# Rework of the block matrix product's piece order and early result hand-off, plus zero-padded query tiles for differential attention

A Trainium2 kernel in Tile, reviewed for correctness before it was run.

## The reference

~~~python
import math
import jax, jax.numpy as jnp
from jax import lax
import numpy as np
D_MODEL = 2048
BATCH = 1
SEQ = 256
DEPTH = 2
HEAD_DIM = 128
MOBA_HEADS = 6
DIFF_HEADS = 6
SGU_GROUPS = 4
SGU_GROUP_DIM = HEAD_DIM
MOBA_WIDTH = MOBA_HEADS * HEAD_DIM
DIFF_WIDTH = DIFF_HEADS * HEAD_DIM
SGU_WIDTH = SGU_GROUPS * SGU_GROUP_DIM
DIFF_QK_DIM = HEAD_DIM // 2
MOBA_BLOCK = 256
MOBA_TOPK = 3
MOBA_Q_CHUNK = 64
ATTN_Q_BLOCK = 128
SGU_CHUNK = 128
D_FF = 4 * D_MODEL
ROPE_THETA = 10000.0
EPS = 1e-6
IN_WIDTH = 3 * MOBA_WIDTH + 3 * DIFF_WIDTH + 2 * SGU_WIDTH
IN_SPLITS = [MOBA_WIDTH, 2 * MOBA_WIDTH, 3 * MOBA_WIDTH,
             3 * MOBA_WIDTH + DIFF_WIDTH, 3 * MOBA_WIDTH + 2 * DIFF_WIDTH,
             3 * MOBA_WIDTH + 3 * DIFF_WIDTH, 3 * MOBA_WIDTH + 3 * DIFF_WIDTH + SGU_WIDTH]
kernel_name = 'hybrid_moba_diffattn_gmlp_trunk'
def rms_norm(x, g):
    xf = x.astype(jnp.float32)
    y = xf * lax.rsqrt(jnp.mean(xf * xf, axis=-1, keepdims=True) + EPS)
    return (y * g.astype(jnp.float32)).astype(x.dtype)
def rope_tables(seq, dim):
    inv = 1.0 / (ROPE_THETA ** (jnp.arange(0, dim, 2, dtype=jnp.float32) / dim))
    ang = jnp.arange(seq, dtype=jnp.float32)[:, None] * inv[None, :]
    return jnp.cos(ang), jnp.sin(ang)
def apply_rope(x, cos, sin):
    half = x.shape[-1] // 2
    bshape = (1, x.shape[1]) + (1,) * (x.ndim - 3) + (half,)
    c = cos.reshape(bshape)
    s = sin.reshape(bshape)
    xf = x.astype(jnp.float32)
    x1, x2 = xf[..., :half], xf[..., half:]
    return jnp.concatenate([x1 * c - x2 * s, x2 * c + x1 * s], axis=-1).astype(x.dtype)
def moba_attention(q, k, v, cos, sin):
    B, S, H, Dh = q.shape
    q = apply_rope(q, cos, sin)
    k = apply_rope(k, cos, sin)
    n_blk = -(-S // MOBA_BLOCK)
    s_pad = n_blk * MOBA_BLOCK
    pad = ((0, 0), (0, 0), (0, s_pad - S), (0, 0))
    q = jnp.pad(q.transpose(0, 2, 1, 3), pad)
    k = jnp.pad(k.transpose(0, 2, 1, 3), pad)
    v = jnp.pad(v.transpose(0, 2, 1, 3), pad)
    kb = k.reshape(B, H, n_blk, MOBA_BLOCK, Dh)
    vb = v.reshape(B, H, n_blk, MOBA_BLOCK, Dh)
    k_mean = jnp.mean(kb.astype(jnp.float32), axis=3)
    scale = Dh ** -0.5
    k_sel = min(MOBA_TOPK, n_blk)
    n_chunks = s_pad // MOBA_Q_CHUNK
    qc = q.reshape(B, H, n_chunks, MOBA_Q_CHUNK, Dh).transpose(2, 0, 1, 3, 4)
    bi = jnp.arange(B)[:, None, None, None]
    hi = jnp.arange(H)[None, :, None, None]
    blk_ids = jnp.arange(n_blk)
    def chunk_fn(args):
        q_c, c = args
        q_start = c * MOBA_Q_CHUNK
        own = q_start // MOBA_BLOCK
        gate = jnp.einsum('bhqd,bhnd->bhqn', q_c.astype(jnp.float32), k_mean)
        gate = jnp.where(blk_ids[None, None, None, :] < own, gate, -jnp.inf)
        _, sel = lax.top_k(gate, k_sel)
        sel_valid = jnp.arange(k_sel) < own
        k_g = kb[bi, hi, sel]
        v_g = vb[bi, hi, sel]
        s_sel = jnp.einsum('bhqd,bhqkld->bhqkl', q_c, k_g).astype(jnp.float32) * scale
        s_sel = jnp.where(sel_valid[None, None, None, :, None], s_sel, -jnp.inf)
        s_sel = s_sel.reshape(B, H, MOBA_Q_CHUNK, k_sel * MOBA_BLOCK)
        k_own = lax.dynamic_slice_in_dim(kb, own, 1, axis=2)[:, :, 0]
        v_own = lax.dynamic_slice_in_dim(vb, own, 1, axis=2)[:, :, 0]
        s_own = jnp.einsum('bhqd,bhld->bhql', q_c, k_own).astype(jnp.float32) * scale
        q_pos = q_start + jnp.arange(MOBA_Q_CHUNK)
        k_pos = own * MOBA_BLOCK + jnp.arange(MOBA_BLOCK)
        s_own = jnp.where(k_pos[None, :] <= q_pos[:, None], s_own, -jnp.inf)
        p = jax.nn.softmax(jnp.concatenate([s_sel, s_own], axis=-1), axis=-1).astype(v.dtype)
        p_sel = p[..., :k_sel * MOBA_BLOCK].reshape(B, H, MOBA_Q_CHUNK, k_sel, MOBA_BLOCK)
        p_own = p[..., k_sel * MOBA_BLOCK:]
        return (jnp.einsum('bhqkl,bhqkld->bhqd', p_sel, v_g)
                + jnp.einsum('bhql,bhld->bhqd', p_own, v_own))
    out = lax.map(chunk_fn, (qc, jnp.arange(n_chunks)))
    out = out.transpose(1, 2, 0, 3, 4).reshape(B, H, s_pad, Dh)[:, :, :S]
    return out.transpose(0, 2, 1, 3)
def diff_attention(q, k, v, lam_params, subln_g, lambda_init, cos, sin):
    B, S, H, _, dq = q.shape
    q = apply_rope(q, cos, sin)
    k = apply_rope(k, cos, sin)
    lp = lam_params.astype(jnp.float32)
    lam = jnp.exp(jnp.sum(lp[0] * lp[1])) - jnp.exp(jnp.sum(lp[2] * lp[3])) + lambda_init
    scale = dq ** -0.5
    nqb = S // ATTN_Q_BLOCK
    qb = q.reshape(B, nqb, ATTN_Q_BLOCK, H, 2, dq).transpose(1, 0, 2, 3, 4, 5)
    k_pos = jnp.arange(S)
    def block_fn(args):
        q_blk, i = args
        s = jnp.einsum('bqhcd,bkhcd->bhcqk', q_blk, k).astype(jnp.float32) * scale
        q_pos = i * ATTN_Q_BLOCK + jnp.arange(ATTN_Q_BLOCK)
        s = jnp.where(k_pos[None, :] <= q_pos[:, None], s, -jnp.inf)
        p = jax.nn.softmax(s, axis=-1)
        a = p[:, :, 0] - lam * p[:, :, 1]
        return jnp.einsum('bhqk,bkhd->bqhd', a.astype(v.dtype), v)
    o = lax.map(block_fn, (qb, jnp.arange(nqb)))
    o = o.transpose(1, 0, 2, 3, 4).reshape(B, S, H, v.shape[-1])
    return rms_norm(o, subln_g) * (1.0 - lambda_init)
def spatial_gating(u, v, ln_g, ln_b, w_s, b_s):
    B, S, G, C = v.shape
    vf = v.astype(jnp.float32)
    mu = jnp.mean(vf, axis=-1, keepdims=True)
    var = jnp.mean(jnp.square(vf - mu), axis=-1, keepdims=True)
    vn = ((vf - mu) * lax.rsqrt(var + EPS) * ln_g.astype(jnp.float32) + ln_b.astype(jnp.float32)).astype(v.dtype)
    nc = S // SGU_CHUNK
    vn = vn.reshape(B, nc, SGU_CHUNK, G, C)
    tri = jnp.tril(jnp.ones((SGU_CHUNK, SGU_CHUNK), dtype=bool))
    w = jnp.where(tri[None], w_s, jnp.zeros_like(w_s))
    mixed = jnp.einsum('gts,bnsgc->bntgc', w, vn) + b_s.T[None, None, :, :, None]
    return u * mixed.reshape(B, S, G, C)
def setup_inputs(seed: int = 0) -> dict:
    key = jax.random.key(seed)
    ks = jax.random.split(key, 14)
    f32 = jnp.float32
    def nrm(k, shape, scale):
        return jax.random.normal(k, shape, f32) * scale
    return {
        'x': nrm(ks[0], (BATCH, SEQ, D_MODEL), 1.0),
        'attn_norm_g': 1.0 + nrm(ks[1], (DEPTH, D_MODEL), 0.02),
        'w_in': nrm(ks[2], (DEPTH, D_MODEL, IN_WIDTH), D_MODEL ** -0.5),
        'diff_lambda': nrm(ks[3], (DEPTH, 4, DIFF_QK_DIM), 0.1),
        'diff_subln_g': 1.0 + nrm(ks[4], (DEPTH, HEAD_DIM), 0.02),
        'sgu_ln_g': 1.0 + nrm(ks[5], (DEPTH, SGU_GROUPS, SGU_GROUP_DIM), 0.02),
        'sgu_ln_b': nrm(ks[6], (DEPTH, SGU_GROUPS, SGU_GROUP_DIM), 0.02),
        'sgu_w': nrm(ks[7], (DEPTH, SGU_GROUPS, SGU_CHUNK, SGU_CHUNK), SGU_CHUNK ** -0.5),
        'sgu_b': 1.0 + nrm(ks[8], (DEPTH, SGU_GROUPS, SGU_CHUNK), 0.1),
        'w_out': nrm(ks[9], (DEPTH, D_MODEL, D_MODEL), D_MODEL ** -0.5),
        'mlp_norm_g': 1.0 + nrm(ks[10], (DEPTH, D_MODEL), 0.02),
        'w_mlp_in': nrm(ks[11], (DEPTH, D_MODEL, D_FF), D_MODEL ** -0.5),
        'w_mlp_out': nrm(ks[12], (DEPTH, D_FF, D_MODEL), D_FF ** -0.5),
        'final_norm_g': 1.0 + nrm(ks[13], (D_MODEL,), 0.02),
    }
def reference(x, attn_norm_g, w_in, diff_lambda, diff_subln_g, sgu_ln_g, sgu_ln_b,
              sgu_w, sgu_b, w_out, mlp_norm_g, w_mlp_in, w_mlp_out, final_norm_g):
    B, S, _ = x.shape
    cos_m, sin_m = rope_tables(S, HEAD_DIM)
    cos_d, sin_d = rope_tables(S, DIFF_QK_DIM)
    for l in range(DEPTH):
        lambda_init = 0.8 - 0.6 * math.exp(-0.3 * l)
        h = rms_norm(x, attn_norm_g[l])
        proj = h @ w_in[l]
        mq, mk, mv, dq, dk, dv, su, sv = jnp.split(proj, IN_SPLITS, axis=-1)
        moba_o = moba_attention(mq.reshape(B, S, MOBA_HEADS, HEAD_DIM),
                                mk.reshape(B, S, MOBA_HEADS, HEAD_DIM),
                                mv.reshape(B, S, MOBA_HEADS, HEAD_DIM), cos_m, sin_m)
        diff_o = diff_attention(dq.reshape(B, S, DIFF_HEADS, 2, DIFF_QK_DIM),
                                dk.reshape(B, S, DIFF_HEADS, 2, DIFF_QK_DIM),
                                dv.reshape(B, S, DIFF_HEADS, HEAD_DIM),
                                diff_lambda[l], diff_subln_g[l], lambda_init, cos_d, sin_d)
        sgu_o = spatial_gating(jax.nn.gelu(su).reshape(B, S, SGU_GROUPS, SGU_GROUP_DIM),
                               jax.nn.gelu(sv).reshape(B, S, SGU_GROUPS, SGU_GROUP_DIM),
                               sgu_ln_g[l], sgu_ln_b[l], sgu_w[l], sgu_b[l])
        mix = jnp.concatenate([moba_o.reshape(B, S, MOBA_WIDTH),
                               diff_o.reshape(B, S, DIFF_WIDTH),
                               sgu_o.reshape(B, S, SGU_WIDTH)], axis=-1)
        x = x + mix @ w_out[l]
        h = rms_norm(x, mlp_norm_g[l])
        x = x + jnp.square(jax.nn.relu(h @ w_mlp_in[l])) @ w_mlp_out[l]
    return rms_norm(x, final_norm_g)
_drawn_inputs = setup_inputs
def setup_inputs(seed=0):
    import zlib
    import numpy as np
    out = dict(_drawn_inputs(seed))
    spreads = {}
    factors = {'diff_lambda': 2.804,
     'diff_subln_g': 5.573,
     'sgu_ln_g': 29.594,
     'sgu_ln_b': 29.069,
     'final_norm_g': 7.801,
     'sgu_b': 4.146,
     'mlp_norm_g': 4.787}
    for name, (base, spread) in spreads.items():
        noise = np.random.default_rng([zlib.crc32(name.encode()), seed]).standard_normal(out[name].shape)
        drawn = base * np.exp(spread * noise) if base else spread * noise
        out[name] = __import__('jax').numpy.asarray(drawn.astype(out[name].dtype))
    for name, factor in factors.items():
        out[name] = (out[name] * factor).astype(out[name].dtype)
    return out
~~~

## The kernel before

This version passed the check below.

~~~python
import math
from collections import deque
from contextlib import ExitStack
import concourse.bass as bass
import concourse.tile as tile
from concourse import mybir
from concourse._compat import with_exitstack
F32 = mybir.dt.float32
F32R = mybir.dt.float32r
AF = mybir.ActivationFunctionType
ALU = mybir.AluOpType
AX = mybir.AxisListType
PSUM = bass.MemoryType.PSUM
P = 128
D = 2048
S = 256
KT = D // P
DEPTH = 2
FF = 4 * D
EPS = 1e-6
GELU_C = 0.7978845608028654
GELU_A = 0.044715
MASKED = -3.0e38
GW = 512
NG = D // GW
FCH = 4
WARM = 2
SP = 4
C_ATT, C_MLP, C_SUB = 0, DEPTH * KT, 2 * DEPTH * KT
C_SGB = C_SUB + DEPTH
NCOLS = C_SGB + 4 * DEPTH
MQ, MK, MV, DQ, DK, DV, SU, SV = 0, 6, 12, 18, 24, 30, 36, 40
@with_exitstack
def trunk(ctx: ExitStack, tc: tile.TileContext, x_in, xT, w_in, w_out, w_mlp_in, w_mlp_out,
          cols, sgu_wT, ln_g, ln_b, fin_g, lam, rope, mask, ident, out):
    nc = tc.nc
    V, A, G, T = nc.vector, nc.scalar, nc.gpsimd, nc.tensor
    cpool = ctx.enter_context(tc.tile_pool(name="cpool", bufs=1))
    raws = ctx.enter_context(tc.tile_pool(name="raws", bufs=3))
    whl = ctx.enter_context(tc.tile_pool(name="whl", bufs=4))
    acts = ctx.enter_context(tc.tile_pool(name="acts", bufs=16))
    tmp = ctx.enter_context(tc.tile_pool(name="tmp", bufs=8))
    small = ctx.enter_context(tc.tile_pool(name="small", bufs=4))
    psg = ctx.enter_context(tc.tile_pool(name="psg", bufs=4, space=PSUM))
    psa = ctx.enter_context(tc.tile_pool(name="psa", bufs=2, space=PSUM))
    stage = {}
    def t1(name):
        return stage["att"].tile([P, S], F32, tag="t1", name=name, bufs=4)
    def t15(name):
        return stage["att"].tile([P, 384], F32, tag="t15", name=name, bufs=4)
    def t2(name):
        return tmp.tile([P, GW], F32, tag="t2", name=name, bufs=4)
    def bank(name, tag="m"):
        return psa.tile([P, GW], F32, tag=tag, name=name)
    xt = [cpool.tile([P, D], F32, name=f"xt{t}") for t in range(2)]
    colt = cpool.tile([P, NCOLS], F32, name="colt")
    nc.scalar.dma_start(colt, cols)
    warm = t2("warm")
    V.memset(warm, 0.0)
    mhalf = cpool.tile([P, 8], F32, name="mhalf")
    G.memset(mhalf, -0.5)
    A.activation(small.tile([P, 8], F32, tag="rs", name="table", bufs=1), mhalf, AF.Copy)
    pw = bank("pw")
    for i in range(WARM):
        T.matmul(pw, lhsT=warm[:, :P], rhs=warm, start=True, stop=True)
    idt = cpool.tile([P, P], F32, name="idt")
    def col(c):
        return colt[:, c:c + 1]
    def pair(name):
        return acts.tile([P, 2, 2 * S], F32R, tag="act", name=name)
    def split(dst, src, gcol=None):
        hi, lo = dst[..., :S], dst[..., S:]
        if gcol is None:
            A.activation(hi, src, AF.Copy)
            V.tensor_tensor(lo, src, hi.bitcast(F32), op=ALU.subtract)
        else:
            A.activation(hi, src, AF.Copy, scale=gcol)
            V.scalar_tensor_tensor(lo, src, gcol, hi.bitcast(F32), op0=ALU.mult, op1=ALU.subtract)
    def load(w, kts, c0, name):
        raw = raws.tile([P, len(kts), GW], F32, tag="raw", name=f"raw_{name}")
        i = 0
        while i < len(kts):
            j = i
            while j + 1 < len(kts) and kts[j + 1] == kts[j] + 1:
                j += 1
            nc.sync.dma_start(raw[:, i:j + 1, :],
                              w[kts[i] * P:(kts[j] + 1) * P, c0:c0 + GW].rearrange("(k p) c -> p k c", p=P))
            i = j + 1
        return raw
    def halves(raw, n, name):
        parts = []
        for i in range(0, n, 2):
            m = min(2, n - i)
            hi = whl.tile([P, m, GW], F32R, tag="hi", name=f"hi_{name}_{i}")
            lo = whl.tile([P, m, GW], F32R, tag="lo", name=f"lo_{name}_{i}")
            A.activation(hi, raw[:, i:i + m, :], AF.Copy)
            V.tensor_tensor(lo, raw[:, i:i + m, :], hi.bitcast(F32), op=ALU.subtract)
            parts += [(hi[:, k, :], lo[:, k, :]) for k in range(m)]
        return parts
    pending = deque()
    def pump(window=2):
        if not pending:
            return
        g = pending.popleft()
        if next(g, "done") != "done":
            pending.insert(min(window - 1, len(pending)), g)
    def drain():
        while pending:
            pump()
    def gemm(w, order, c0, lhs, name, sizes=(4, 4, 4, 4), before=None):
        ps = [psg.tile([P, GW], F32, tag="g", name=f"pg{t}_{name}") for t in range(2)]
        i = 0
        for size in sizes:
            ks = order[i:i + size]
            if before:
                before(ks)
            for k, (hi, lo) in zip(ks, halves(load(w, ks, c0, f"{name}_{i}"), len(ks), f"{name}_{i}")):
                a, j = lhs[k]
                first, last = i == 0, i == len(order) - 1
                i += 1
                for t in range(2):
                    ah, al = a[:, j, t * P:(t + 1) * P], a[:, j, S + t * P:S + (t + 1) * P]
                    T.matmul(ps[t], lhsT=ah, rhs=hi, start=first, stop=False)
                    T.matmul(ps[t], lhsT=al, rhs=hi, start=False, stop=False)
                    T.matmul(ps[t], lhsT=ah, rhs=lo, start=False, stop=last)
                pump()
        return ps
    def product(ps, lhs, parts, start=False):
        for j, (hi, lo) in enumerate(parts):
            ah, al = lhs(j)
            first, last = start and j == 0, j == len(parts) - 1
            T.matmul(ps, lhsT=ah, rhs=hi, start=first, stop=False, skip_group_check=True)
            T.matmul(ps, lhsT=al, rhs=hi, start=False, stop=False, skip_group_check=True)
            T.matmul(ps, lhsT=ah, rhs=lo, start=False, stop=last, skip_group_check=True)
            if j % 2:
                pump()
    def gemm7(w, c0, lhs, sums, rest, keep, name, moved=False):
        def rawb(two, half):
            t = stage["mlp"].tile([P, SP, GW], F32, tag="rawb", name=f"rb{two}{half}_{name}", bufs=3)
            src = w[:2 * SP * P, c0 + half * GW:c0 + (half + 1) * GW].rearrange("(k two p) c -> two p k c", two=2, p=P)
            nc.sync.dma_start(t, src[two])
            return t
        def direct(k, t):
            def get(j):
                a, h = lhs[2 * j + k]
                return a[:, h, t * P:(t + 1) * P], a[:, h, S + t * P:S + (t + 1) * P]
            return get
        def summed(i):
            def get(j):
                e = sums[j]
                return e[:, 0, i], e[:, 1, i]
            return get
        def add(dst, src):
            V.tensor_tensor(dst, dst, src, op=ALU.add)
        px, py, pz, pw = (psg.tile([P, GW], F32, tag="g", name=f"p{c}_{name}") for c in "xyzw")
        raw = {}
        def plain(half, i):
            if i % 2 == 0:
                raw[half] = load(w, rest[2 * i:2 * i + 4], c0 + half * GW, f"{name}{half}{i}")
            ks = rest[2 * i:2 * i + 2]
            for k, (hi, lo) in zip(ks, halves(raw[half][:, i % 2 * 2:i % 2 * 2 + 2, :], 2, f"{name}{half}{i}")):
                a, h = lhs[k]
                for t, ps in enumerate(((pz, px), (py, pw))[half]):
                    ah, al = a[:, h, t * P:(t + 1) * P], a[:, h, S + t * P:S + (t + 1) * P]
                    first, last = k == rest[0] and t == half, k == ks[-1]
                    T.matmul(ps, lhsT=ah, rhs=hi, start=first, stop=False, skip_group_check=True)
                    T.matmul(ps, lhsT=al, rhs=hi, start=False, stop=False, skip_group_check=True)
                    T.matmul(ps, lhsT=ah, rhs=lo, start=False, stop=last, skip_group_check=True)
                pump()
        b11, b12 = rawb(0, 0), rawb(0, 1)
        product(px, direct(0, 0), halves(b11, SP, f"b11{name}"), start=True)
        add(b11, b12)
        keep("s1", px)
        b22 = rawb(1, 1)
        product(py, direct(0, 1), halves(b11, SP, f"t1{name}"), start=True)
        add(b11, b22)
        keep("s5", py)
        if moved:
            G.dma_start(b12, b22, accum_op=ALU.add)
        plain(1, 0)
        plain(1, 1)
        product(px, summed(0), halves(b11, SP, f"t2{name}"))
        keep("v2", px)
        plain(1, 2)
        product(py, summed(1), halves(b22, SP, f"b22{name}"))
        if not moved:
            add(b12, b22)
        plain(1, 3)
        product(px, summed(2), halves(b12, SP, f"t3{name}"))
        b21 = rawb(1, 0)
        keep("v3", px)
        plain(0, 0)
        add(b11, b21)
        plain(0, 1)
        product(px, direct(1, 1), halves(b11, SP, f"t4{name}"))
        plain(0, 2)
        product(pz, direct(1, 0), halves(b21, SP, f"b21{name}"))
        plain(0, 3)
        return [[pz, py], [px, pw]]
    def turned(src, c, name, tag="m"):
        pT = bank(f"pT_{name}", tag).rearrange("p (k s) -> p k s", k=2)
        for k in range(2):
            for t in range(2):
                T.transpose(pT[:, k, t * P:(t + 1) * P], src[t][:, c + k * P:c + (k + 1) * P], idt)
        return pT
    def turn(dst, src, c, k0, name, gain=None, sums=None):
        for i in range(0, GW // P, 2):
            pT = turned(src, c + i * P, f"{name}{i}", "s" if i else "m")
            d = pair(f"{name}{i}")
            if sums is not None and (k0 + i) // 2 < SP:
                a = stage["mlp"].tile([P, 2, S], F32, tag="a", name=f"a_{name}{i}", bufs=1)
                if gain is None:
                    A.activation(a, pT, AF.Copy)
                else:
                    for j in range(2):
                        A.activation(a[:, j], pT[:, j], AF.Copy, scale=col(gain + k0 + i + j))
                b = stage["mlp"].tile([P, 3, P], F32, tag="b", name=f"b_{name}{i}", bufs=1)
                a11, a21, a12, a22 = a[:, 0, :P], a[:, 0, P:], a[:, 1, :P], a[:, 1, P:]
                V.tensor_tensor(b[:, 2], a11, a21, op=ALU.subtract)
                V.tensor_tensor(a21, a21, a22, op=ALU.subtract)
                V.tensor_tensor(b[:, 0], a21, a11, op=ALU.subtract)
                V.tensor_tensor(b[:, 1], a12, b[:, 0], op=ALU.add)
                split(d, a)
                e = stage["mlp"].tile([P, 2, 3, P], F32R, tag="e", name=f"e_{name}{i}", bufs=2 * SP)
                A.activation(e[:, 0], b, AF.Copy)
                V.tensor_tensor(e[:, 1], b, e[:, 0].bitcast(F32), op=ALU.subtract)
                sums[(k0 + i) // 2] = e
            elif gain is None:
                split(d, pT)
            else:
                for j in range(2):
                    split(d[:, j], pT[:, j], col(gain + k0 + i + j))
            for j in range(2):
                dst[k0 + i + j] = (d, j)
            yield
    def sums(name):
        return small.tile([P, 2, NG], F32, tag="ss", name=f"ss_{name}", bufs=3)
    def square_sum(ss, t, g, name):
        A.activation(t2(f"sq_{name}{t}{g}"), xt[t][:, g * GW:(g + 1) * GW], AF.Square, accum_out=ss[:, t, g:g + 1])
    def rstd(ss, name):
        rc = small.tile([P, 2], F32, tag="rc", name=f"rc_{name}", bufs=3)
        V.reduce_sum(rc, ss, axis=AX.X)
        V.tensor_scalar(rc, rc, 1.0 / D, EPS, op0=ALU.mult, op1=ALU.add)
        G.tensor_tensor(rc, rc, mhalf[:, :2], op=ALU.pow)
        return rc
    def gelu2(z, u):
        A.activation(u, z, AF.Square, scale=math.sqrt(GELU_A))
        V.scalar_tensor_tensor(u, u, 1.0, z, op0=ALU.add, op1=ALU.mult)
        A.activation(u, u, AF.Tanh, scale=GELU_C)
        V.scalar_tensor_tensor(z, u, 1.0, z, op0=ALU.add, op1=ALU.mult)
    def bcast(src, n, name, tag):
        t = stage["att"].tile([P, n], F32, tag=tag, name=name, bufs=1)
        nc.sync.dma_start(t, src.partition_broadcast(P))
        return t
    xa = [None] * KT
    def load_x(ks):
        n = len(ks)
        x0 = acts.tile([P, 4, S], F32, tag="act", name=f"x0_{ks[0]}")
        nc.sync.dma_start(x0[:, :n, :], xT[:, ks[0]:ks[0] + n, :])
        d = None
        for i, k in enumerate(ks):
            if d is None or k % 2 == 0:
                d = pair(f"xa0_{k}")
            split(d[:, k % 2], x0[:, i, :], col(C_ATT + k))
            xa[k] = (d, k % 2)
    def load_xt(ks):
        t, h = divmod(ks[0] // 4, 2)
        nc.sync.dma_start(xt[t][:, h * 2 * GW:(h + 1) * 2 * GW],
                          x_in[t * P:(t + 1) * P, h * 2 * GW:(h + 1) * 2 * GW])
    ss_a = None
    for l in range(DEPTH):
        lam_init = 0.8 - 0.6 * math.exp(-0.3 * l)
        wi, wo, w1, w2 = w_in[l], w_out[l], w_mlp_in[l], w_mlp_out[l]
        allk = list(range(KT))
        close_att = ExitStack()
        att = stage["att"] = close_att.enter_context(tc.tile_pool(name=f"att{l}", bufs=8))
        ropet = att.tile([P, 2, 4, 64], F32, name=f"ropet{l}", tag="rope", bufs=1)
        maskt = att.tile([P, 2 * P], F32, name=f"maskt{l}", tag="mask", bufs=1)
        if l == 0:
            psv = gemm(wi, allk, SV * P, xa, "sv0", sizes=(2, 2, 4, 4, 4), before=load_x)
            ps8 = gemm(wi, allk, 8 * GW, xa, "wi08", before=load_xt)
            nc.sync.dma_start(idt, ident)
            ss_a = sums("a0")
            for t in range(2):
                for g in range(NG):
                    square_sum(ss_a, t, g, "a0")
        else:
            psv = gemm(wi, allk, SV * P, xa, f"sv{l}")
            ps8 = gemm(wi, allk, 8 * GW, xa, f"wi{l}8")
        drain()
        nc.sync.dma_start(maskt, mask)
        nc.sync.dma_start(ropet, rope)
        rc = rstd(ss_a, f"a{l}")
        tabs = att.tile([P, 2, 4, 64], F32, tag="tabs", name=f"tabs_{l}", bufs=1)
        for t in range(2):
            V.tensor_scalar(tabs[:, t], ropet[:, t], rc[:, t:t + 1], None, op0=ALU.mult)
        lng = bcast(ln_g[l], GW, f"lng_{l}", "lng")
        lnb = bcast(ln_b[l], GW, f"lnb_{l}", "lnb")
        lamt = t1(f"lamt_{l}")
        nc.sync.dma_start(lamt, lam[l].partition_broadcast(P))
        swt = att.tile([P, 4, P], F32, tag="swt", name=f"swt_{l}", bufs=1)
        nc.sync.dma_start(swt, sgu_wT[l])
        G.affine_select(out=swt, in_=swt, pattern=[[0, 4], [1, P]], compare_op=ALU.is_ge,
                        fill=0.0, base=0, channel_multiplier=-1)
        lp = small.tile([P, 2, 64], F32, tag="lp", name=f"lp_{l}", bufs=1)
        lv = lamt.rearrange("p (a b) -> p a b", b=64)
        V.tensor_tensor(lp, lv[:, 0::2, :], lv[:, 1::2, :], op=ALU.mult)
        ls = small.tile([P, 2], F32, tag="ls", name=f"ls_{l}", bufs=1)
        V.reduce_sum(ls, lp, axis=AX.X)
        A.activation(ls, ls, AF.Exp)
        nlam = small.tile([P, 1], F32, tag="nlam", name=f"nlam_{l}", bufs=2)
        V.tensor_tensor(nlam, ls[:, 1:2], ls[:, 0:1], op=ALU.subtract)
        V.tensor_scalar(nlam, nlam, lam_init, None, op0=ALU.subtract)
        gsub = small.tile([P, 1], F32, tag="gsub", name=f"gsub_{l}", bufs=2)
        V.tensor_scalar(gsub, col(C_SUB + l), 1.0 - lam_init, None, op0=ALU.mult)
        mix = [None] * KT
        def mix_half(k):
            if mix[k ^ 1] is None:
                d = pair(f"mix{l}_{k // 2}")
            else:
                d = mix[k ^ 1][0]
            mix[k] = (d, k % 2)
            return d[:, k % 2]
        vn, mixed = [], []
        for t in range(2):
            z = att.tile([P, GW], F32, tag="vn", name=f"svz_{l}_{t}", bufs=2)
            A.activation(z, psv[t], AF.Copy, scale=rc[:, t:t + 1])
            vn.append(z)
        def mixing():
            mv = small.tile([P, 2, 4, 2], F32, tag="mv", name=f"mv_{l}", bufs=1)
            for t in range(2):
                z = vn[t]
                gelu2(z, t2(f"svu_{l}_{t}"))
                yield
                for g in range(4):
                    st = small.tile([P, 6], F32, tag="bst", name=f"bst_{l}{t}{g}")
                    V.bn_stats(st, z[:, g * P:(g + 1) * P])
                    V.bn_aggr(mv[:, t, g, :], st)
                yield
            rs = small.tile([P, 8], F32, tag="rs", name=f"rs_{l}", bufs=1)
            V.tensor_scalar(rs, mv[:, :, :, 1].rearrange("p t g -> p (t g)"), 4 * EPS, None, op0=ALU.add)
            G.tensor_tensor(rs, rs, mhalf, op=ALU.pow)
            nb = small.tile([P, 8], F32, tag="nb", name=f"nb_{l}", bufs=1)
            V.scalar_tensor_tensor(nb, mv[:, :, :, 0].rearrange("p t g -> p (t g)"), -1.0, rs,
                                   op0=ALU.mult, op1=ALU.mult)
            for t in range(2):
                for g in range(4):
                    zz, i = vn[t][:, g * P:(g + 1) * P], 4 * t + g
                    A.activation(zz, zz, AF.Identity, scale=rs[:, i:i + 1], bias=nb[:, i:i + 1])
                V.tensor_tensor(vn[t], vn[t], lng, op=ALU.mult)
                V.tensor_tensor(vn[t], vn[t], lnb, op=ALU.add)
                yield
            yield
            for n in range(2):
                pm = bank(f"pm_{l}_{n}")
                for g in range(4):
                    T.matmul(pm[:, g * P:(g + 1) * P], lhsT=swt[:, g, :], rhs=vn[n][:, g * P:(g + 1) * P],
                             start=True, stop=True)
                mb = vn[n]
                for g in range(4):
                    A.activation(mb[:, g * P:(g + 1) * P], pm[:, g * P:(g + 1) * P], AF.Identity,
                                 bias=col(C_SGB + 4 * l + g))
                mixed.append(mb)
                yield
        vh, qt, kt = {}, {}, {}
        def softmax(pS, scale, name):
            e = t15(f"e_{name}")
            mx = small.tile([P, 2], F32, tag="mx", name=f"mx_{name}")
            sm = small.tile([P, 2], F32, tag="sm", name=f"sm_{name}")
            for i, (a, b) in enumerate(((0, P), (P, 3 * P))):
                V.tensor_tensor_reduce(e[:, a:b], pS[:, a:b], maskt[:, S - (b - a):], -scale, -MASKED, ALU.add, ALU.min,
                                       mx[:, i:i + 1])
            for i, (a, b) in enumerate(((0, P), (P, 3 * P))):
                A.activation(e[:, a:b], e[:, a:b], AF.Exp, bias=mx[:, i:i + 1], scale=-1.0,
                             accum_out=sm[:, i:i + 1])
            V.reciprocal(sm, sm)
            return e, sm
        def scores(qk, rows, name):
            pS = bank(f"ps_{name}", "s")
            q, k = qk[rows, :S], qk[rows, S:]
            T.matmul(pS[:, 0:P], lhsT=q[:, 0:P], rhs=k[:, 0:P], start=True, stop=True)
            T.matmul(pS[:, P:3 * P], lhsT=q[:, P:S], rhs=k, start=True, stop=True)
            return pS
        def turned_qk(sec, h, name):
            pT = bank(f"pqk_{name}")
            for i, src in enumerate((qt, kt)):
                rot, c = src[sec, h]
                for t in range(2):
                    T.transpose(pT[:, (2 * i + t) * P:(2 * i + t + 1) * P], rot[t][:, c:c + P], idt)
            qk = stage["att"].tile([P, 2 * S], F32, tag="qk", name=f"qk_{name}", bufs=4)
            A.activation(qk, pT, AF.Copy)
            return qk
        def probs_t(p, name):
            pT = bank(f"pT_{name}", "s")
            for i in range(3):
                T.transpose(pT[:, i * P:(i + 1) * P], p[:, i * P:(i + 1) * P], idt)
            pt = t15(f"pt_{name}")
            A.activation(pt, pT[:, :384], AF.Copy)
            return pt
        def differential(h):
            n = f"d{l}{h}"
            qk = turned_qk("d", h, n)
            yield
            e0, s0 = softmax(scores(qk, slice(0, 64), n + "a"), 0.125, n + "a")
            yield
            e1, s1 = softmax(scores(qk, slice(64, 128), n + "b"), 0.125, n + "b")
            V.tensor_scalar(s1, s1, nlam, None, op0=ALU.mult)
            for j, (a, b) in enumerate(((0, P), (P, 3 * P))):
                A.activation(e0[:, a:b], e0[:, a:b], AF.Copy, scale=s0[:, j:j + 1])
                V.scalar_tensor_tensor(e0[:, a:b], e1[:, a:b], s1[:, j:j + 1], e0[:, a:b],
                                       op0=ALU.mult, op1=ALU.add)
            yield
            pt = probs_t(e0, n)
            vs = vh["d", h]
            yield
            po = bank(f"po_{n}")
            T.matmul(po[:, 0:P], lhsT=pt[:, 0:P], rhs=vs[0], start=True, stop=True)
            T.matmul(po[:, P:S], lhsT=pt[:, P:S], rhs=vs[0], start=True, stop=False)
            T.matmul(po[:, P:S], lhsT=pt[:, S:3 * P], rhs=vs[1], start=False, stop=True)
            o = t1(f"o_{n}")
            ssq = small.tile([P, 2], F32, tag="ssq", name=f"ssq_{n}")
            for t in range(2):
                A.activation(o[:, t * P:(t + 1) * P], po[:, t * P:(t + 1) * P], AF.Square,
                             accum_out=ssq[:, t:t + 1])
            V.tensor_scalar(ssq, ssq, 1.0 / P, EPS, op0=ALU.mult, op1=ALU.add)
            G.tensor_tensor(ssq, ssq, mhalf[:, :2], op=ALU.pow)
            for t in range(2):
                A.activation(o[:, t * P:(t + 1) * P], po[:, t * P:(t + 1) * P], AF.Copy, scale=ssq[:, t:t + 1])
            yield
            yield
            pT = bank(f"poT_{n}")
            for t in range(2):
                T.transpose(pT[:, t * P:(t + 1) * P], o[:, t * P:(t + 1) * P], idt)
            split(mix_half(6 + h), pT[:, :S], gsub)
        def block_attention(h):
            n = f"m{l}{h}"
            qk = turned_qk("m", h, n)
            yield
            e, s = softmax(scores(qk, slice(0, P), n), P ** -0.5, n)
            for j, (a, b) in enumerate(((0, P), (P, 3 * P))):
                A.activation(e[:, a:b], e[:, a:b], AF.Copy, scale=s[:, j:j + 1])
            yield
            pt = probs_t(e, n)
            vs = vh["m", h]
            yield
            po = bank(f"po_{n}")
            T.matmul(po[:, :S], lhsT=vs[0], rhs=pt[:, :S], start=True, stop=False)
            T.matmul(po[:, P:S], lhsT=vs[1], rhs=pt[:, S:3 * P], start=False, stop=True)
            split(mix_half(h), po[:, :S])
        def rotate(dst, ps, a, n, half, tab):
            for t in range(2):
                s4 = ps[t][:, a:a + n * P].rearrange("p (h e f) -> p h e f", e=2, f=half)
                d4 = dst[t][:, a:a + n * P].rearrange("p (h e f) -> p h e f", e=2, f=half)
                b = t2(f"rb_{l}_{a}_{t}")[:, :n * P]
                b4 = b.rearrange("p (h e f) -> p h e f", e=2, f=half)
                m = n * P // half
                cos = tabs[:, t, tab, :half]
                V.tensor_tensor(dst[t][:, a:a + n * P].rearrange("p (m f) -> p m f", f=half),
                                ps[t][:, a:a + n * P].rearrange("p (m f) -> p m f", f=half),
                                cos.unsqueeze(1).to_broadcast([P, m, half]), op=ALU.mult)
                sb = tabs[:, t, tab + 1, :half].unsqueeze(1).to_broadcast([P, m // 2, half])
                V.scalar_tensor_tensor(b4[:, :, 0, :], s4[:, :, 1, :], -1.0, sb, op0=ALU.mult, op1=ALU.mult)
                V.tensor_tensor(b4[:, :, 1, :], s4[:, :, 0, :], sb, op=ALU.mult)
                V.tensor_tensor(dst[t][:, a:a + n * P], dst[t][:, a:a + n * P], b, op=ALU.add)
        def take(g, ps):
            rot = None
            i = 0
            while i < 4:
                sec, h = divmod(4 * g + i, 6)
                n = min(4 - i, 6 - h)
                if sec in (2, 5):
                    for t in range(2):
                        v = stage["att"].tile([P, n * P], F32, tag=f"v{n}", name=f"v_{l}_{g}_{i}_{t}", bufs=4)
                        A.activation(v, ps[t][:, i * P:(i + n) * P], AF.Copy, scale=rc[:, t:t + 1])
                        for j in range(n):
                            vh.setdefault(("m" if sec == 2 else "d", h + j), []).append(v[:, j * P:(j + 1) * P])
                else:
                    if rot is None:
                        rot = [stage["att"].tile([P, GW], F32, tag="rot", name=f"rot_{l}_{g}_{t}", bufs=6) for t in range(2)]
                    half, tab = (64, 0) if sec < 2 else (32, 2)
                    rotate(rot, ps, i * P, n, half, tab)
                    for j in range(n):
                        (qt if sec % 3 == 0 else kt)["m" if sec < 2 else "d", h + j] = (rot, (i + j) * P)
                i += n
        def gate(ps):
            zs = []
            for t in range(2):
                z = t2(f"su{l}{t}")
                A.activation(z, ps[t], AF.Copy, scale=rc[:, t:t + 1])
                gelu2(z, t2(f"suu{l}{t}"))
                V.scalar_tensor_tensor(z, mixed[t], 0.5, z, op0=ALU.mult, op1=ALU.mult)
                zs.append(z)
                yield
            yield from turn(mix, zs, 0, 12, f"mg{l}_")
        pending.append(mixing())
        for g in (8, 7, 6, 5, 4, 3, 2, 1, 0, 9):
            ps = ps8 if g == 8 else gemm(wi, allk, g * GW, xa, f"wi{l}{g}")
            if g == 9:
                pending.append(gate(ps))
            else:
                take(g, ps)
            for h in {5: (2, 3, 4, 5), 4: (0, 1)}.get(g, ()):
                pending.append(differential(h))
            for h in {1: (4, 5), 0: (0, 1, 2, 3)}.get(g, ()):
                pending.append(block_attention(h))
        class Late(list):
            def __getitem__(self, k):
                while mix[k] is None:
                    pump()
                return mix[k]
        order = [8, 9, 10, 11, 6, 7, 4, 5, 0, 1, 2, 3, 12, 13, 14, 15]
        ss_m = sums(f"m{l}")
        xm, xs = [None] * KT, [None] * SP
        close_mlp = ExitStack()
        for g in range(NG):
            ps = gemm(wo, order, g * GW, Late(), f"wo{l}{g}")
            for t in range(2):
                xg = xt[t][:, g * GW:(g + 1) * GW]
                V.tensor_tensor(xg, xg, ps[t], op=ALU.add)
                square_sum(ss_m, t, g, f"m{l}")
            if g == 0:
                drain()
                close_att.close()
                mlp = stage["mlp"] = close_mlp.enter_context(tc.tile_pool(name=f"mlp{l}", bufs=4))
            pending.append(turn(xm, xt, g * GW, 4 * g, f"xm{l}_{g}_", C_MLP + l * KT, sums=xs))
        fin = l == DEPTH - 1
        ss_a = sums(f"n{l}")
        xa = [None] * KT
        class Want:
            def __init__(self, src):
                self.src = src
            def __getitem__(self, k):
                while self.src[k] is None:
                    pump()
                return self.src[k]
        fw = FF // FCH
        late = sorted(allk[2 * SP:], key=lambda k: (k >= 8, k < 12))
        rm = r2 = None
        def hidden(hid, hs, zs, k0, name):
            qs = []
            for t, (z, held) in enumerate(zs):
                r = t2(f"r_{name}{t}") if held is None else held
                A.activation(r, z, AF.Relu)
                A.activation(r, r, AF.Square)
                qs.append(r)
            yield
            yield from turn(hid, qs, 0, k0, name, sums=hs)
        for c in range(FCH):
            hid, hs = [None] * KT, [None] * SP
            for g in range(2):
                kept = {}
                def keep(what, ps, kept=kept, n=f"{l}{c}{g}"):
                    k = mlp.tile([P, GW], F32, tag="kept", name=f"k{what}h{n}", bufs=4)
                    if what == "v3":
                        V.tensor_tensor(k, kept["s5"], ps, op=ALU.subtract)
                    else:
                        A.activation(k, ps, AF.Copy)
                    kept[what] = k
                ps = gemm7(w1, c * fw + 2 * g * GW, Want(xm), Want(xs), allk[2 * SP:], keep, f"h{l}{c}{g}", moved=True)
                z11, z12, z22 = kept["s1"], kept["v2"], kept["v3"]
                V.scalar_tensor_tensor(z12, z12, -1.0, ps[0][1], op0=ALU.mult, op1=ALU.add)
                V.tensor_tensor(z22, z22, ps[1][1], op=ALU.add)
                pending.append(hidden(hid, hs, ((z12, z12), (z22, z22)), 8 * g + 4, f"hid{l}{c}{g}b"))
                V.tensor_tensor(z11, z11, ps[0][0], op=ALU.add)
                pending.append(hidden(hid, hs, ((z11, z11), (ps[1][0], None)), 8 * g, f"hid{l}{c}{g}a"))
                if r2 is None:
                    rm = rstd(ss_m, f"m{l}")
                    r2 = small.tile([P, 4], F32, tag="r2", name=f"r2_{l}", bufs=2)
                    V.tensor_tensor(r2[:, :2], rm, rm, op=ALU.mult)
                    V.tensor_scalar(r2[:, 2:], r2[:, :2], -1.0, None, op0=ALU.mult)
            for g in range(2):
                def xg(t, half, g=g):
                    return xt[t][:, (2 * g + half) * GW:(2 * g + half + 1) * GW]
                kept = {}
                def keep(what, ps, kept=kept, n=f"{l}{c}{g}"):
                    k = mlp.tile([P, GW], F32, tag="kept", name=f"k{what}o{n}", bufs=4)
                    if what == "v3":
                        k = kept["s5"]
                        V.tensor_tensor(k, k, ps, op=ALU.subtract)
                        A.activation(k, k, AF.Copy, scale=r2[:, 1:2])
                    else:
                        i = {"s1": 0, "v2": 2, "s5": None}[what]
                        A.activation(k, ps, AF.Copy, **({} if i is None else {"scale": r2[:, i:i + 1]}))
                    kept[what] = k
                ps = gemm7(w2[c * fw:(c + 1) * fw], 2 * g * GW, Want(hid), Want(hs), late, keep, f"o{l}{c}{g}")
                for half in (1, 0):
                    for t in range(2):
                        V.scalar_tensor_tensor(xg(t, half), ps[t][half], r2[:, t:t + 1], xg(t, half),
                                               op0=ALU.mult, op1=ALU.add)
                        k = kept.get({(0, 0): "s1", (0, 1): "v2", (1, 1): "v3"}.get((t, half)))
                        if k is not None and c < FCH - 1:
                            G.dma_start(xg(t, half), k, accum_op=ALU.add)
                        elif k is not None:
                            V.tensor_tensor(xg(t, half), xg(t, half), k, op=ALU.add)
                        if c == FCH - 1:
                            square_sum(ss_a, t, 2 * g + half, f"n{l}")
                    if c == FCH - 1 and not fin:
                        q = 2 * g + half
                        pending.append(turn(xa, xt, q * GW, 4 * q, f"xa{l + 1}_{q}_", C_ATT + (l + 1) * KT))
        close_mlp.close()
        if not fin:
            xa_all = xa
            xa = Want(xa_all)
    gfin = raws.tile([P, 4, GW], F32, tag="raw", name="gfin").rearrange("p a b -> p (a b)")
    nc.scalar.dma_start(gfin, fin_g.partition_broadcast(P))
    for g in range(NG):
        for t in range(2):
            if g < NG - 1:
                xg = xt[t][:, g * GW:(g + 1) * GW]
                V.tensor_tensor(xg, xg, gfin[:, g * GW:(g + 1) * GW], op=ALU.mult)
    rc = rstd(ss_a, "fin")
    for g in (3, 0, 1, 2):
        for t in range(2):
            xg = xt[t][:, g * GW:(g + 1) * GW]
            if g == NG - 1:
                V.scalar_tensor_tensor(xg, xg, rc[:, t:t + 1], gfin[:, g * GW:(g + 1) * GW], op0=ALU.mult, op1=ALU.mult)
            elif t:
                V.tensor_scalar(xg, xg, rc[:, t:t + 1], None, op0=ALU.mult)
            else:
                A.activation(xg, xg, AF.Copy, scale=rc[:, t:t + 1])
            (nc.sync if t else nc.scalar).dma_start(out[t * P:(t + 1) * P, g * GW:(g + 1) * GW], xg)
def _feature_major(a):
    import numpy as np
    a = a.reshape(a.shape[:-1] + (a.shape[-1] // P, P))
    return np.moveaxis(a, -1, 0).reshape(P, -1)
def _rope_consts():
    import numpy as np
    t = np.arange(S, dtype=np.float32)
    tabs = np.zeros((S, 4, 64), np.float32)
    for i, dim in enumerate((P, P // 2)):
        inv = (np.float32(1.0) / (np.float32(10000.0) ** (np.arange(0, dim, 2, dtype=np.float32) / np.float32(dim)))).astype(np.float32)
        ang = t[:, None] * inv[None, :]
        tabs[:, 2 * i, :dim // 2] = np.cos(ang).astype(np.float32)
        tabs[:, 2 * i + 1, :dim // 2] = np.sin(ang).astype(np.float32)
    return np.ascontiguousarray(tabs.reshape(2, P, 4, 64).transpose(1, 0, 2, 3))
def kernel(**inputs):
    import numpy as np
    import concourse.bacc as bacc
    from concourse.bass_utils import run_bass_kernel_spmd as launch
    inp = {k: np.asarray(v) for k, v in inputs.items()}
    tri = np.where(np.arange(P)[None, :] <= np.arange(P)[:, None], 0.0, MASKED).astype(np.float32)
    arrays = {
        "x_in": inp["x"][0],
        "xT": np.ascontiguousarray(inp["x"][0].T.reshape(KT, P, S).transpose(1, 0, 2)),
        "w_in": inp["w_in"], "w_out": inp["w_out"], "w_mlp_in": inp["w_mlp_in"], "w_mlp_out": inp["w_mlp_out"],
        "cols": np.ascontiguousarray(np.concatenate(
            [_feature_major(inp[n]) for n in ("attn_norm_g", "mlp_norm_g", "diff_subln_g")]
            + [inp["sgu_b"].transpose(2, 0, 1).reshape(P, -1)], axis=1)),
        "sgu_wT": np.ascontiguousarray(inp["sgu_w"].transpose(0, 3, 1, 2)),
        "ln_g": inp["sgu_ln_g"].reshape(DEPTH, 512), "ln_b": inp["sgu_ln_b"].reshape(DEPTH, 512),
        "fin_g": inp["final_norm_g"], "lam": inp["diff_lambda"].reshape(DEPTH, 256),
        "rope": _rope_consts(),
        "mask": np.ascontiguousarray(np.concatenate([np.zeros((P, P), np.float32), tri], axis=1)),
        "ident": np.eye(P, dtype=np.float32),
    }
    arrays = {k: np.ascontiguousarray(v) for k, v in arrays.items()}
    nc = bacc.Bacc("TRN2", target_bir_lowering=False, num_devices=1)
    args = [nc.dram_tensor(k, a.shape, mybir.dt.from_np(a.dtype), kind="ExternalInput").ap() for k, a in arrays.items()]
    args.append(nc.dram_tensor("y", (S, D), F32, kind="ExternalOutput").ap())
    with tile.TileContext(nc) as tc:
        trunk(tc, *args)
    r = launch(nc, [arrays], core_ids=[0])
    return np.asarray(r.results[0]["y"])[None]
~~~

## The change

The change keeps the tensor engine busier in the seven-product MLP matmul. The plain pieces are reordered so that work on a fresh bank covers the copy-out of a busy one, the `b12 += b22` addition moves earlier behind the last split of the previous operand, and the two finished banks go to a `second` callback before the product ends. In differential attention each head's two 64-row queries are stored in 128-row tiles whose other half is zero, so both score products use all rows against one shared key tile. Scaling the rope table in place and halving the `qk` buffers pays for the new tiles.

~~~diff
--- before.py
+++ after.py
@@ -86,17 +86,19 @@
             nc.sync.dma_start(raw[:, i:j + 1, :],
                               w[kts[i] * P:(kts[j] + 1) * P, c0:c0 + GW].rearrange("(k p) c -> p k c", p=P))
             i = j + 1
         return raw
+    last_lo = [None]
     def halves(raw, n, name):
         parts = []
         for i in range(0, n, 2):
             m = min(2, n - i)
             hi = whl.tile([P, m, GW], F32R, tag="hi", name=f"hi_{name}_{i}")
             lo = whl.tile([P, m, GW], F32R, tag="lo", name=f"lo_{name}_{i}")
             A.activation(hi, raw[:, i:i + m, :], AF.Copy)
-            V.tensor_tensor(lo, raw[:, i:i + m, :], hi.bitcast(F32), op=ALU.subtract)
+            made = V.tensor_tensor(lo, raw[:, i:i + m, :], hi.bitcast(F32), op=ALU.subtract)
             parts += [(hi[:, k, :], lo[:, k, :]) for k in range(m)]
+        last_lo[0] = made.ins
         return parts
     pending = deque()
     def pump(window=2):
         if not pending:
@@ -133,9 +135,9 @@
             T.matmul(ps, lhsT=al, rhs=hi, start=False, stop=False, skip_group_check=True)
             T.matmul(ps, lhsT=ah, rhs=lo, start=False, stop=last, skip_group_check=True)
             if j % 2:
                 pump()
-    def gemm7(w, c0, lhs, sums, rest, keep, name, moved=False):
+    def gemm7(w, c0, lhs, sums, rest, keep, second, name, moved=False):
         def rawb(two, half):
             t = stage["mlp"].tile([P, SP, GW], F32, tag="rawb", name=f"rb{two}{half}_{name}", bufs=3)
             src = w[:2 * SP * P, c0 + half * GW:c0 + (half + 1) * GW].rearrange("(k two p) c -> two p k c", two=2, p=P)
             nc.sync.dma_start(t, src[two])
@@ -157,17 +159,24 @@
         def plain(half, i):
             if i % 2 == 0:
                 raw[half] = load(w, rest[2 * i:2 * i + 4], c0 + half * GW, f"{name}{half}{i}")
             ks = rest[2 * i:2 * i + 2]
-            for k, (hi, lo) in zip(ks, halves(raw[half][:, i % 2 * 2:i % 2 * 2 + 2, :], 2, f"{name}{half}{i}")):
+            parts = list(zip(ks, halves(raw[half][:, i % 2 * 2:i % 2 * 2 + 2, :], 2, f"{name}{half}{i}")))
+            def piece(k, hi, lo, t):
                 a, h = lhs[k]
-                for t, ps in enumerate(((pz, px), (py, pw))[half]):
-                    ah, al = a[:, h, t * P:(t + 1) * P], a[:, h, S + t * P:S + (t + 1) * P]
-                    first, last = k == rest[0] and t == half, k == ks[-1]
-                    T.matmul(ps, lhsT=ah, rhs=hi, start=first, stop=False, skip_group_check=True)
-                    T.matmul(ps, lhsT=al, rhs=hi, start=False, stop=False, skip_group_check=True)
-                    T.matmul(ps, lhsT=ah, rhs=lo, start=False, stop=last, skip_group_check=True)
-                pump()
+                ps = ((pz, px), (py, pw))[half][t]
+                ah, al = a[:, h, t * P:(t + 1) * P], a[:, h, S + t * P:S + (t + 1) * P]
+                first, last = k == rest[0] and t == half, k == ks[-1]
+                T.matmul(ps, lhsT=ah, rhs=hi, start=first, stop=False, skip_group_check=True)
+                T.matmul(ps, lhsT=al, rhs=hi, start=False, stop=False, skip_group_check=True)
+                T.matmul(ps, lhsT=ah, rhs=lo, start=False, stop=last, skip_group_check=True)
+            order = [(0, 0), (0, 1), (1, 0), (1, 1)] if i else [(j, t) for t in (half, 1 - half) for j in (0, 1)]
+            for n, (j, t) in enumerate(order):
+                k, (hi, lo) = parts[j]
+                piece(k, hi, lo, t)
+                if n % 2:
+                    pump()
+        n = len(rest) // 2
         b11, b12 = rawb(0, 0), rawb(0, 1)
         product(px, direct(0, 0), halves(b11, SP, f"b11{name}"), start=True)
         add(b11, b12)
         keep("s1", px)
@@ -178,26 +187,31 @@
         if moved:
             G.dma_start(b12, b22, accum_op=ALU.add)
         plain(1, 0)
         plain(1, 1)
-        product(px, summed(0), halves(b11, SP, f"t2{name}"))
+        t2 = halves(b11, SP, f"t2{name}")
+        if not moved:
+            with tc.issue_after(last_lo[0]):
+                add(b12, b22)
+        product(px, summed(0), t2)
         keep("v2", px)
-        plain(1, 2)
+        for i in range(2, n - 1):
+            plain(1, i)
         product(py, summed(1), halves(b22, SP, f"b22{name}"))
-        if not moved:
-            add(b12, b22)
-        plain(1, 3)
+        plain(1, n - 1)
         product(px, summed(2), halves(b12, SP, f"t3{name}"))
         b21 = rawb(1, 0)
         keep("v3", px)
         plain(0, 0)
+        second(py, pw)
         add(b11, b21)
         plain(0, 1)
         product(px, direct(1, 1), halves(b11, SP, f"t4{name}"))
-        plain(0, 2)
+        for i in range(2, n - 1):
+            plain(0, i)
         product(pz, direct(1, 0), halves(b21, SP, f"b21{name}"))
-        plain(0, 3)
-        return [[pz, py], [px, pw]]
+        plain(0, n - 1)
+        return pz, px
     def turned(src, c, name, tag="m"):
         pT = bank(f"pT_{name}", tag).rearrange("p (k s) -> p k s", k=2)
         for k in range(2):
             for t in range(2):
@@ -206,9 +220,9 @@
     def turn(dst, src, c, k0, name, gain=None, sums=None):
         for i in range(0, GW // P, 2):
             pT = turned(src, c + i * P, f"{name}{i}", "s" if i else "m")
             d = pair(f"{name}{i}")
-            if sums is not None and (k0 + i) // 2 < SP:
+            if sums is not None and (k0 + i) // 2 < len(sums):
                 a = stage["mlp"].tile([P, 2, S], F32, tag="a", name=f"a_{name}{i}", bufs=1)
                 if gain is None:
                     A.activation(a, pT, AF.Copy)
                 else:
@@ -290,9 +304,9 @@
         drain()
         nc.sync.dma_start(maskt, mask)
         nc.sync.dma_start(ropet, rope)
         rc = rstd(ss_a, f"a{l}")
-        tabs = att.tile([P, 2, 4, 64], F32, tag="tabs", name=f"tabs_{l}", bufs=1)
+        tabs = ropet
         for t in range(2):
             V.tensor_scalar(tabs[:, t], ropet[:, t], rc[:, t:t + 1], None, op0=ALU.mult)
         lng = bcast(ln_g[l], GW, f"lng_{l}", "lng")
         lnb = bcast(ln_b[l], GW, f"lnb_{l}", "lnb")
@@ -362,8 +376,14 @@
                                  bias=col(C_SGB + 4 * l + g))
                 mixed.append(mb)
                 yield
         vh, qt, kt = {}, {}, {}
+        halfq = []
+        for i in range(2):
+            z = att.tile([P, 2, S], F32, tag=f"halfq{i}", name=f"halfq{l}{i}", bufs=1)
+            G.memset(z[64:, 0], 0.0)
+            G.memset(z[:64, 1], 0.0)
+            halfq.append(z)
         def softmax(pS, scale, name):
             e = t15(f"e_{name}")
             mx = small.tile([P, 2], F32, tag="mx", name=f"mx_{name}")
             sm = small.tile([P, 2], F32, tag="sm", name=f"sm_{name}")
@@ -374,11 +394,10 @@
                 A.activation(e[:, a:b], e[:, a:b], AF.Exp, bias=mx[:, i:i + 1], scale=-1.0,
                              accum_out=sm[:, i:i + 1])
             V.reciprocal(sm, sm)
             return e, sm
-        def scores(qk, rows, name):
+        def scores(q, k, name):
             pS = bank(f"ps_{name}", "s")
-            q, k = qk[rows, :S], qk[rows, S:]
             T.matmul(pS[:, 0:P], lhsT=q[:, 0:P], rhs=k[:, 0:P], start=True, stop=True)
             T.matmul(pS[:, P:3 * P], lhsT=q[:, P:S], rhs=k, start=True, stop=True)
             return pS
         def turned_qk(sec, h, name):
@@ -386,11 +405,18 @@
             for i, src in enumerate((qt, kt)):
                 rot, c = src[sec, h]
                 for t in range(2):
                     T.transpose(pT[:, (2 * i + t) * P:(2 * i + t + 1) * P], rot[t][:, c:c + P], idt)
-            qk = stage["att"].tile([P, 2 * S], F32, tag="qk", name=f"qk_{name}", bufs=4)
+            if sec == "d":
+                z = halfq[h % len(halfq)]
+                k = stage["att"].tile([P, S], F32, tag="dk", name=f"dk_{name}", bufs=2)
+                for i, rows in enumerate((slice(0, 64), slice(64, P))):
+                    A.activation(z[rows, i], pT[rows, :S], AF.Copy)
+                A.activation(k, pT[:, S:], AF.Copy)
+                return z[:, 0], z[:, 1], k
+            qk = stage["att"].tile([P, 2 * S], F32, tag="qk", name=f"qk_{name}", bufs=2)
             A.activation(qk, pT, AF.Copy)
-            return qk
+            return qk[:, :S], qk[:, S:]
         def probs_t(p, name):
             pT = bank(f"pT_{name}", "s")
             for i in range(3):
                 T.transpose(pT[:, i * P:(i + 1) * P], p[:, i * P:(i + 1) * P], idt)
@@ -398,13 +424,13 @@
             A.activation(pt, pT[:, :384], AF.Copy)
             return pt
         def differential(h):
             n = f"d{l}{h}"
-            qk = turned_qk("d", h, n)
-            yield
-            e0, s0 = softmax(scores(qk, slice(0, 64), n + "a"), 0.125, n + "a")
-            yield
-            e1, s1 = softmax(scores(qk, slice(64, 128), n + "b"), 0.125, n + "b")
+            q0, q1, k = turned_qk("d", h, n)
+            yield
+            e0, s0 = softmax(scores(q0, k, n + "a"), 0.125, n + "a")
+            yield
+            e1, s1 = softmax(scores(q1, k, n + "b"), 0.125, n + "b")
             V.tensor_scalar(s1, s1, nlam, None, op0=ALU.mult)
             for j, (a, b) in enumerate(((0, P), (P, 3 * P))):
                 A.activation(e0[:, a:b], e0[:, a:b], AF.Copy, scale=s0[:, j:j + 1])
                 V.scalar_tensor_tensor(e0[:, a:b], e1[:, a:b], s1[:, j:j + 1], e0[:, a:b],
@@ -433,11 +459,11 @@
                 T.transpose(pT[:, t * P:(t + 1) * P], o[:, t * P:(t + 1) * P], idt)
             split(mix_half(6 + h), pT[:, :S], gsub)
         def block_attention(h):
             n = f"m{l}{h}"
-            qk = turned_qk("m", h, n)
-            yield
-            e, s = softmax(scores(qk, slice(0, P), n), P ** -0.5, n)
+            q, k = turned_qk("m", h, n)
+            yield
+            e, s = softmax(scores(q, k, n), P ** -0.5, n)
             for j, (a, b) in enumerate(((0, P), (P, 3 * P))):
                 A.activation(e[:, a:b], e[:, a:b], AF.Copy, scale=s[:, j:j + 1])
             yield
             pt = probs_t(e, n)
@@ -555,15 +581,17 @@
                         V.tensor_tensor(k, kept["s5"], ps, op=ALU.subtract)
                     else:
                         A.activation(k, ps, AF.Copy)
                     kept[what] = k
-                ps = gemm7(w1, c * fw + 2 * g * GW, Want(xm), Want(xs), allk[2 * SP:], keep, f"h{l}{c}{g}", moved=True)
+                done = []
+                pz, px = gemm7(w1, c * fw + 2 * g * GW, Want(xm), Want(xs), allk[2 * SP:], keep,
+                               lambda *ps, done=done: done.extend(ps), f"h{l}{c}{g}", moved=True)
                 z11, z12, z22 = kept["s1"], kept["v2"], kept["v3"]
-                V.scalar_tensor_tensor(z12, z12, -1.0, ps[0][1], op0=ALU.mult, op1=ALU.add)
-                V.tensor_tensor(z22, z22, ps[1][1], op=ALU.add)
+                V.scalar_tensor_tensor(z12, z12, -1.0, done[0], op0=ALU.mult, op1=ALU.add)
+                V.tensor_tensor(z22, z22, done[1], op=ALU.add)
                 pending.append(hidden(hid, hs, ((z12, z12), (z22, z22)), 8 * g + 4, f"hid{l}{c}{g}b"))
-                V.tensor_tensor(z11, z11, ps[0][0], op=ALU.add)
-                pending.append(hidden(hid, hs, ((z11, z11), (ps[1][0], None)), 8 * g, f"hid{l}{c}{g}a"))
+                V.tensor_tensor(z11, z11, pz, op=ALU.add)
+                pending.append(hidden(hid, hs, ((z11, z11), (px, None)), 8 * g, f"hid{l}{c}{g}a"))
                 if r2 is None:
                     rm = rstd(ss_m, f"m{l}")
                     r2 = small.tile([P, 4], F32, tag="r2", name=f"r2_{l}", bufs=2)
                     V.tensor_tensor(r2[:, :2], rm, rm, op=ALU.mult)
@@ -581,12 +609,11 @@
                     else:
                         i = {"s1": 0, "v2": 2, "s5": None}[what]
                         A.activation(k, ps, AF.Copy, **({} if i is None else {"scale": r2[:, i:i + 1]}))
                     kept[what] = k
-                ps = gemm7(w2[c * fw:(c + 1) * fw], 2 * g * GW, Want(hid), Want(hs), late, keep, f"o{l}{c}{g}")
-                for half in (1, 0):
+                def update(half, ps, c=c, g=g, kept=kept, xg=xg):
                     for t in range(2):
-                        V.scalar_tensor_tensor(xg(t, half), ps[t][half], r2[:, t:t + 1], xg(t, half),
+                        V.scalar_tensor_tensor(xg(t, half), ps[t], r2[:, t:t + 1], xg(t, half),
                                                op0=ALU.mult, op1=ALU.add)
                         k = kept.get({(0, 0): "s1", (0, 1): "v2", (1, 1): "v3"}.get((t, half)))
                         if k is not None and c < FCH - 1:
                             G.dma_start(xg(t, half), k, accum_op=ALU.add)
@@ -596,8 +623,10 @@
                             square_sum(ss_a, t, 2 * g + half, f"n{l}")
                     if c == FCH - 1 and not fin:
                         q = 2 * g + half
                         pending.append(turn(xa, xt, q * GW, 4 * q, f"xa{l + 1}_{q}_", C_ATT + (l + 1) * KT))
+                update(0, gemm7(w2[c * fw:(c + 1) * fw], 2 * g * GW, Want(hid), Want(hs), late, keep,
+                                lambda *ps, update=update: update(1, ps), f"o{l}{c}{g}"))
         close_mlp.close()
         if not fin:
             xa_all = xa
             xa = Want(xa_all)
~~~

## The check

The check is the build for the chip, then a run in the instruction-level simulator with its race detector on. The run must end, and the outputs must be finite and agree with the reference within bounds. The ways it can end:

A. it passes
B. a data race: two accesses to the same memory (SBUF, PSUM or DRAM) that nothing orders, a PSUM bank conflict among them
C. a semaphore race: a wait that different increments can meet, or an increment or clear that is not ordered with a wait and can change what the wait sees
D. deadlock or hang: instructions wait on each other for ever, whether the build finds the cycle, the simulator stops, or the run times out
E. NaN or inf turns up in an output or on the way
F. wrong values: finite, but they differ from the reference by more than the check allows
G. a read of memory that was never written or still holds another tile's data, or an access out of bounds
H. the build refuses the kernel: no space, an operand or instruction that the hardware rules do not allow, or a check of the builder such as low-precision accumulation
I. the chip stops the program with an error

## The review, before the run

**`halfq` reuse (highest risk).** Two persistent tiles per layer are picked by `halfq[h % len(halfq)]`. GpSimd zeroes `z[64:, 0]` and `z[:64, 1]` once. ScalarE then writes only `z[:64, 0]` and `z[64:, 1]`, so the zeros survive every head and all four quarters are written before any matmul reads them.

The tiles are not reallocated per head, so head order matters. A later head's copy must be traced after both `scores` calls of the earlier head on the same tile.
- `pump` reinserts a generator at `min(window - 1, len(pending))`, which is index 1. At most two generators are therefore active.
- The differential heads are queued as 2, 3, 4, 5, 0, 1, with equal step counts and strict alternation. The older head ends first, and overlapping pairs are (2,3), (3,4), (4,5), (5,0), (0,1).
- Each pair has opposite parity, so the tracked read-then-write order is the right one.
- `drain()` runs before `close_att.close()`, so no head crosses a layer.

**Score values.** `z[:, 0]` is [q0; 0] and `z[:, 1]` is [0; q1]. With `k` holding all 128 rows, the added terms are zero times finite. Reads from PSUM and writes to SBUF start at partition 0 or 64 on both sides.

**`dk` and `qk`, two buffers each.** Each is read within the next one or two steps of its own generator. A third head starts only after one has ended, so no slot wait points at a reader traced later.

**SBUF space.** Before: `qk` 4×2 KiB plus `tabs` 2 KiB, 10 KiB per partition. After: `halfq` 4, `dk` 2 and `qk` 4, again 10 KiB.

**`tabs = ropet`.** The multiply has identical input and output patterns, once per `t`. The table is reloaded each layer.

**`plain` and PSUM flags.** For `i == 0` the order takes `t = half` first.
- `plain(1, 0)` opens `pw`, and `plain(0, 0)` opens `pz`. `first` is `k == rest[0] and t == half`, so the start flag lands on the first matmul into each bank.
- `py` and `px` continue with start false, after `keep("s5", py)` and `keep("v3", px)` have been traced.
- The PSUM page of the Trainium skill says a starting matmul clears only its own bank's bits. Each of the four accumulators has its own bank.
- First-write order stays px, py, pw, pz. There are still two pumps per call.

**`second(py, pw)`.** The last write to `pw` is `plain(1, n - 1)`, and the `summed(1)` product is already in `py`. Here `n` is 4, so the loops give the same pieces as before. `kept["v2"]` and `kept["v3"]` exist by then. The old `ps[t][1]` was (py, pw) and `ps[t][0]` was (pz, px), which matches `update(1, ps)`, `update(0, ...)` and `done[0]`, `done[1]`.

**Closures.** `update` binds `c`, `g`, `kept` and `xg` as defaults. `xa`, `ss_a` and `r2` are read at call time with the current layer's values. The local `t2` in `gemm7` shadows the helper, but nothing inside `gemm7` calls that helper.

**Earlier `add(b12, b22)`.** The raw `b12` was last read by `add(b11, b12)`, and `b22` is only read. The new edge runs from an earlier VectorE instruction to a later one, and the `whl` slots that the earlier one waits for are freed by matmuls traced before it, so it closes no cycle. Only `halves(b12)` needs the result.

**Earlier `turn(xa, ...)` in the last chunk.** Eight `hid` pairs plus eight `xa` pairs fill the 16 `act` slots. The `xm` pairs have had their last readers traced. This `turn` uses no `mlp` tile, so closing that pool is safe.

**`kept`.** Slot pressure only falls, because `v2` and the reused `s5` are consumed earlier. `(k0 + i) // 2 < len(sums)` still compares with 4.

**Numerics.** In the block product only the order between banks moves, not the order of additions within each bank's fp32 sum.

**Least trust.** The persistent `halfq` tiles rest on the pump window staying at two. After that comes the `made.ins` handle given to `tc.issue_after`, which the diff alone cannot confirm.

Chances: A 86%, B 2%, C 1%, D 4%, E 1%, F 2%, G 1%, H 3%, I 0%.

Forecast: A

## The result

The version passed the check. It also gave the right result on a Trainium2 chip.

## Why

The check passed and the chip gave the right result. No runs with a part left out are shown, so the reasons below come from the code, and every slip named is not run.

**Reused query tiles.** `z = halfq[h % len(halfq)]` is written by ScalarE in `turned_qk` and read by the two `scores` calls of the same head. Tile orders accesses as they are traced, so an overwrite traced too early would be ordered faithfully and give wrong numbers.

The tracing order is safe by count. A differential head takes seven resumes, because it has six yields. `pump` puts a generator back at index 1, so two alternate. `mixing` takes ten resumes and ends within the sixteen pumps of the `g == 7` product, so the queue is empty when heads 2, 3, 4, 5 are appended. Head 2 then ends on pump 13, head 3 on pump 14, and head 4 makes its first copy on pump 15.

With only one tile, head 3's copy on pump 2 would replace head 2's queries before its first scores on pump 3. With a window of three, head 4's copy into tile 0 would be traced on that same pump. The single tile would give finite, wrong scores.

**Zero halves.** `G.memset(z[64:, 0], 0.0)` and `G.memset(z[:64, 1], 0.0)` run once per layer, after each new `att` pool is opened. The copies `z[rows, i]` never touch the zeroed quarters. A copy of all 128 rows into both halves would add the other component's dot product to each score. A missing memset would expose never-written memory, which the simulator fills with NaN.

**PSUM start flags.** In `plain` with `i == 0`, pieces with `t == half` come first. Half 1 opens `pw` and half 0 opens `pz`, and `first` is `k == rest[0] and t == half`, which is the first piece traced into that bank.

`py` and `px` continue their sums after their copy-outs. Had the flag gone to `py` or `px`, the partial sum would have been overwritten. Had `(1, half)` been traced before `(0, half)`, the later start would have discarded the earlier piece.

**Early hand-off.** `second(py, pw)` follows `plain(0, 0)`. The last writes to both banks are in `plain(1, n - 1)`, and `product(py, summed(1), ...)` is earlier still. Called before `plain(1, n - 1)`, the callback `update` would have consumed incomplete sums; the other callback only stores the two banks in `done`. The mapping agrees with the old `[[pz, py], [px, pw]]`: half 1 is `(py, pw)` and half 0 is `(pz, px)`.

**Earlier `add(b12, b22)`.** Raw `b12` was last read by `add(b11, b12)`, and `halves(b12, ...)` is later. The `tc.issue_after(last_lo[0])` edge joins an earlier VectorE instruction to a later one, so it follows the code's order, and edges that all follow that order form no cycle.

**Earlier `turn(xa, ...)`.** In the last chunk of layer 0 this turn can run while the product still reads `hid`. Eight `hid` pairs and eight `xa` pairs make exactly the sixteen `act` slots, and the `xm` readers were all traced before. With too few slots, a new pair could wait for a `hid` reader that is traced later.

**In-place rope table.** `tabs = ropet` is scaled once, and `nc.sync.dma_start(ropet, rope)` reloads it in each layer. With the tile and its load moved out of the layer loop, layer 1 would multiply by both layers' factors.

**Space.** `qk` and `tabs` took 10 KiB per partition before. `halfq`, `dk` and `qk` take 10 KiB now.

The evidence does not settle whether the change is faster, how close the numbers come to the bounds, or which of these orderings the run actually exercised with little slack.

## On a chip

The chip gave the right result here, which answers the question for that run of this kernel on these inputs only. A simulator pass alone leaves open how the silicon treats PSUM's written-bits, which the Trainium skill's "PSUM — Partial Sum Buffer" page describes as cleared per bank and quadrant and inherited from earlier kernels, with no error raised on a mistake. In the code, each of the four accumulators has its own bank and is opened by a start flag, so it does not depend on inherited bits.

## The review in hindsight

The forecast was right. The deciding step was to treat `halfq` as a hazard of tracing order: "a later head's copy must be traced after both `scores` calls of the earlier head on the same tile". The review closed it with the window of two and the parity of the queue order 2, 3, 4, 5, 0, 1. The start flags were also checked against the first matmul into each bank, and `second(py, pw)` against the earlier writes to its two banks.

One detail is inaccurate. The review lists (3,4) and (5,0) among the overlapping pairs. Counting seven resumes per head, head 3 ends on the pump after head 2 ends, before head 4 starts, so only (2,3), (4,5) and (0,1) overlap. The longer list is a safe superset, and the conclusion stands.

The doubt over `made.ins` was fairly marked as open from the diff, and the passing build settled it.

## What to carry to other kernels

When per-item tiles become a few persistent tiles chosen by an index, count how many items the software scheduler keeps active and in what order. Dependency tracking preserves the traced order even when that order is wrong. When matmul pieces are reordered, check that the start flag still falls on the first piece traced into each bank and on no bank that holds a partial sum. When a result is handed off early, find the last writer of each buffer and confirm that the hand-off follows it.
